# A change to a kernel

A Trainium2 kernel in Tile. Each change is traced through the code before it is run; then its result is given, and at the end why.

## The inputs

From the reference program:

~~~python
D_MODEL = 1024
BATCH = 1
SEQ = 256
DEPTH = 2
RMS_EPS = 1e-6
Q_BLOCK = 128
NEG_INF = -1e30
T5_BUCKETS = 32
T5_MAX_EXACT = T5_BUCKETS // 2
T5_MAX_DISTANCE = 1024
DIFF_HEADS = 4
DIFF_HEAD_DIM = 64
DIFF_QK_WIDTH = DIFF_HEADS * 2 * DIFF_HEAD_DIM
DIFF_V_WIDTH = DIFF_HEADS * 2 * DIFF_HEAD_DIM
MOBA_HEADS = 4
MOBA_HEAD_DIM = 128
MOBA_BLOCK = 256
MOBA_TOPK = 3
MOBA_Q_CHUNK = 32
MOBA_WIDTH = MOBA_HEADS * MOBA_HEAD_DIM
MLA_HEADS = 8
MLA_Q_RANK = 256
MLA_KV_RANK = 128
MLA_NOPE_DIM = 64
MLA_ROPE_DIM = 32
MLA_V_DIM = 64
MLA_WIDTH = MLA_HEADS * MLA_V_DIM
ROPE_THETA = 10000.0
N_BRANCH = 3
BRANCH_WIDTH = 512
N_BIAS_HEADS = DIFF_HEADS + MOBA_HEADS
D_FF = 4 * D_MODEL
IN_SPLITS = (DIFF_QK_WIDTH, DIFF_QK_WIDTH, DIFF_V_WIDTH,
             MOBA_WIDTH, MOBA_WIDTH, MOBA_WIDTH,
             MLA_Q_RANK, MLA_KV_RANK, MLA_ROPE_DIM,
             N_BRANCH * D_MODEL)
IN_OFFSETS = tuple(sum(IN_SPLITS[:i + 1]) for i in range(len(IN_SPLITS) - 1))
def setup_inputs(seed: int = 0) -> dict:
    key = jax.random.key(seed)
    ks = jax.random.split(key, 20)
    def nrm(k, shape, scale):
        return jax.random.normal(k, shape, jnp.float32) * scale
    x = nrm(ks[0], (BATCH, SEQ, D_MODEL), 1.0)
    offsets = jax.random.randint(ks[1], (BATCH, 1), 0, 4096, dtype=jnp.int32)
    positions = offsets + jnp.arange(SEQ, dtype=jnp.int32)[None, :]
    return {
        'x': x,
        'positions': positions,
        'rel_bias': nrm(ks[2], (T5_BUCKETS, N_BIAS_HEADS), 0.5),
        'norm_mix_pre': 1.0 + nrm(ks[3], (DEPTH, D_MODEL), 0.05),
        'norm_mix_post': 1.0 + nrm(ks[4], (DEPTH, D_MODEL), 0.05),
        'norm_mlp_pre': 1.0 + nrm(ks[5], (DEPTH, D_MODEL), 0.05),
        'norm_mlp_post': 1.0 + nrm(ks[6], (DEPTH, D_MODEL), 0.05),
        'w_in': nrm(ks[7], (DEPTH, D_MODEL, D_IN), D_MODEL ** -0.5),
        'diff_lambda': nrm(ks[8], (DEPTH, 4, DIFF_HEAD_DIM), 0.1),
        'diff_subln': 1.0 + nrm(ks[9], (DEPTH, 2 * DIFF_HEAD_DIM), 0.05),
        'mla_q_norm': 1.0 + nrm(ks[10], (DEPTH, MLA_Q_RANK), 0.05),
        'mla_w_uq': nrm(ks[11], (DEPTH, MLA_Q_RANK, MLA_HEADS * (MLA_NOPE_DIM + MLA_ROPE_DIM)), MLA_Q_RANK ** -0.5),
        'mla_kv_norm': 1.0 + nrm(ks[12], (DEPTH, MLA_KV_RANK), 0.05),
        'mla_w_ukv': nrm(ks[13], (DEPTH, MLA_KV_RANK, MLA_HEADS * (MLA_NOPE_DIM + MLA_V_DIM)), MLA_KV_RANK ** -0.5),
        'w_branch': nrm(ks[14], (DEPTH, N_BRANCH, BRANCH_WIDTH, D_MODEL), BRANCH_WIDTH ** -0.5),
        'w_out': nrm(ks[15], (DEPTH, D_MODEL, D_MODEL), D_MODEL ** -0.5),
        'w_up': nrm(ks[16], (DEPTH, D_MODEL, D_FF), D_MODEL ** -0.5),
        'w_down': nrm(ks[17], (DEPTH, D_FF, D_MODEL), D_FF ** -0.5),
    }
def setup_inputs(seed=0):
    import zlib
    import numpy as np
    out = dict(_drawn_inputs(seed))
    spreads = {}
    factors = {'mla_q_norm': 5.9, 'mla_kv_norm': 3.0}
    for name, (base, spread) in spreads.items():
        noise = np.random.default_rng([zlib.crc32(name.encode()), seed]).standard_normal(out[name].shape)
        drawn = base * np.exp(spread * noise) if base else spread * noise
        out[name] = __import__('jax').numpy.asarray(drawn.astype(out[name].dtype))
    for name, factor in factors.items():
        out[name] = (out[name] * factor).astype(out[name].dtype)
    return out
~~~

## The kernel

This version passes the check below.

~~~python
import math
from contextlib import ExitStack
import concourse.bass as bass
import concourse.tile as tile
from concourse import mybir
from concourse.masks import make_identity
from concourse._compat import with_exitstack
F32 = mybir.dt.float32
BF16 = mybir.dt.bfloat16
F32R = mybir.dt.float32r
I32 = mybir.dt.int32
AF = mybir.ActivationFunctionType
OP = mybir.AluOpType
D = 1024
S = 256
DEPTH = 2
KT = D // 128
EPS = 1e-6
NEG = -1e30
D_FF = 4096
OFF = dict(dq=0, dk=512, dv=1024, mq=1536, mk=2048, mv=2560, c=3072, g=3488)
CW = 416
MAGIC = 12582912.0
PI_PARTS = (3.140625, 0.00096893310546875, -1.2814998626708984e-06, 1.979060471057892e-09,
            5.115907697472721e-12)
SIN_COEF = (1.0, -0.1666666716337204, 0.008333330973982811, -0.00019840845197904855,
            2.7524476990947733e-06, -2.3874981991411914e-08)
BUCKET_START = tuple(range(17)) + (21, 27, 35, 46, 59, 77, 99, 128, 166, 216)
@with_exitstack
def trunk(ctx: ExitStack, tc: tile.TileContext, x, positions, rel_bias, norm_mix_pre, norm_mix_post,
          norm_mlp_pre, norm_mlp_post, w_in, diff_lambda, diff_subln, mla_q_norm, mla_w_uq,
          mla_kv_norm, mla_w_ukv, w_branch, w_out, w_up, w_down, onehot, inv_freq, out):
    nc = tc.nc
    PSUM = bass.MemoryType.PSUM
    consts = ctx.enter_context(tc.tile_pool(name="consts", bufs=1))
    raws = ctx.enter_context(tc.tile_pool(name="raws", bufs=5))
    whi = ctx.enter_context(tc.tile_pool(name="whi", bufs=6))
    wlo = ctx.enter_context(tc.tile_pool(name="wlo", bufs=6))
    slab = ctx.enter_context(tc.tile_pool(name="slab", bufs=13))
    souts = ctx.enter_context(tc.tile_pool(name="souts", bufs=6))
    gpool = ctx.enter_context(tc.tile_pool(name="gates", bufs=6))
    work = ctx.enter_context(tc.tile_pool(name="work", bufs=1))
    prep = ctx.enter_context(tc.tile_pool(name="prep", bufs=3))
    small = ctx.enter_context(tc.tile_pool(name="small", bufs=4))
    dram = ctx.enter_context(tc.tile_pool(name="dram", bufs=1, space=bass.MemoryType.DRAM))
    p_acc = ctx.enter_context(tc.tile_pool(name="pacc", bufs=4, space=PSUM))
    p_mm = ctx.enter_context(tc.tile_pool(name="pmm", bufs=2, space=PSUM))
    p_tr = ctx.enter_context(tc.tile_pool(name="ptr", bufs=2, space=PSUM))
    def slab_tile(shape, name):
        return slab.tile(shape, F32, tag="slab", name=name)
    def slab_r(name):
        return slab.tile([128, 2, 2, 256], F32R, tag="slab", name=name)
    def out_r(name):
        return souts.tile([128, 2, 2, 256], F32R, tag="souts", name=name)
    def work_tile(name, tag, n, bufs):
        return work.tile([128, n], F32, tag=tag, name=name, bufs=bufs)
    def prep_tile(name, n=512):
        return prep.tile([128, n], F32, tag="prep", name=name)
    def acc_tile(name):
        return p_acc.tile([128, 512], F32, tag="acc", name=name)
    def mm_tile(name):
        return p_mm.tile([128, 512], F32, tag="mm", name=name)
    def tr_tile(name):
        return p_tr.tile([128, 512], F32, tag="tr", name=name)
    def small_tile(name, n=2, bufs=4):
        return small.tile([128, n], F32, tag=name, name=name, bufs=bufs)
    n_rows = 16 + 16 + 4 + 2 + 2
    rows0 = consts.tile([16, 128], F32, name="rows0")
    rows1 = consts.tile([n_rows - 16, 128], F32, name="rows1")
    nc.scalar.dma_start(rows0, norm_mix_pre.rearrange("l (k p) -> (l k) p", p=128))
    ident = consts.tile([128, 128], F32, name="ident")
    make_identity(nc, ident[:])
    halves = consts.tile([128, 8], F32, name="halves")
    nc.gpsimd.memset(halves, -0.5)
    junk = consts.tile([128, 512], BF16, name="junk")
    nc.scalar.activation(junk[:, :8], halves, AF.Exp)
    x_keep = dram.tile([2, 128, D], F32, name="x_keep")
    def load_x(t, src):
        r = slab_tile([128, D], "x")
        for h in range(2):
            nc.sync.dma_start(r[:, h * 512:(h + 1) * 512], src[:, h * 512:(h + 1) * 512])
        return r
    def more_rows():
        nc.gpsimd.dma_start(rows1[0:16], norm_mlp_pre.rearrange("l (k p) -> (l k) p", p=128))
        nc.gpsimd.dma_start(rows1[16:20], mla_q_norm.rearrange("l (k p) -> (l k) p", p=128))
        nc.gpsimd.dma_start(rows1[20:22], mla_kv_norm)
        nc.gpsimd.dma_start(rows1[22:24], diff_subln)
    cols = consts.tile([128, n_rows], F32, name="cols")
    def setup_cols(rows, at, n):
        p = acc_tile("pcols")
        nc.tensor.transpose(p[:, :n], rows[:], ident[:n, :n])
        nc.vector.tensor_copy(cols[:, at:at + n], p[:, :n])
    def rpow(o, v, n):
        nc.gpsimd.tensor_tensor(o, v, halves[:, :n], op=OP.pow)
    def order_after(i, before):
        tc.add_manual_dep(i.ins, before.ins.name,
                          mybir.DependencyInfo(mybir.DependencyClass.NoSync, mybir.DependencyReason.DATA),
                          reason="issue order of one engine")
    def split(dst_hi, dst_lo, src, quick=False):
        if quick:
            nc.vector.tensor_copy(dst_hi, src)
        else:
            nc.scalar.activation(dst_hi, src, AF.Copy)
        nc.vector.tensor_tensor(dst_lo, src, dst_hi.bitcast(F32), op=OP.subtract)
    def chunk(src, nk, c, name, parts=None, spare=None, quick=False):
        n = nk * c
        raw = raws.tile([128, 1024], F32, tag="raw", name=f"raw_{name}")
        rv = raw[:, :n].rearrange("p (k c) -> p k c", k=nk)
        nc.sync.dma_start(rv, src)
        if spare is None:
            hi = whi.tile([128, 1024], F32R, tag="hi", name=f"hi_{name}")
            lo = wlo.tile([128, 1024], F32R, tag="lo", name=f"lo_{name}")
        else:
            pool, tag = spare
            hi = pool.tile([128, 1024], F32R, tag=tag, name=f"hi_{name}")
            lo = pool.tile([128, 1024], F32R, tag=tag, name=f"lo_{name}")
        if parts is None:
            split(hi[:, :n], lo[:, :n], raw[:, :n], quick)
        else:
            at = 0
            for v in parts(raw):
                m = v.shape[1] * v.shape[2]
                o = [t[:, at:at + m].rearrange("p (a b) -> p a b", a=v.shape[1]) for t in (hi, lo)]
                split(o[0], o[1], v)
                at += m
        return [(hi[:, k * c:(k + 1) * c], lo[:, k * c:(k + 1) * c]) for k in range(nk)]
    def wslice(w2d, k0, nk, c0, c):
        return w2d[k0 * 128:(k0 + nk) * 128, c0:c0 + c].rearrange("(k p) c -> p k c", p=128)
    def load_t(w2d, c0, c, name, kts=KT):
        nk = 1024 // c
        r = []
        for k0 in range(0, kts, nk):
            r += chunk(wslice(w2d, k0, nk, c0, c), nk, c, f"{name}_{k0}")
        return r
    def load_f(w2d, c0, name, kts=KT):
        r = []
        for k0 in range(0, kts, 4):
            r += chunk(wslice(w2d, k0, 4, c0, 256), 4, 256, f"{name}_{k0}")
        return [[(h[:, b * 128:(b + 1) * 128], l[:, b * 128:(b + 1) * 128]) for h, l in r] for b in range(2)]
    def mm3(ps, stat, mov, first, last):
        (sh, sl), (mh, ml) = stat, mov
        i = nc.tensor.matmul(ps, sh, mh, start=first, stop=False)
        nc.tensor.matmul(ps, sh, ml, start=False, stop=False)
        nc.tensor.matmul(ps, sl, mh, start=False, stop=last)
        return i
    def mm_group(ps, stats, movs):
        n = len(stats)
        for i in range(n):
            mm3(ps, stats[i], movs[i], i == 0, i == n - 1)
    def toks(act, t):
        return [(h[:, t * 128:(t + 1) * 128], l[:, t * 128:(t + 1) * 128]) for h, l in act]
    def new_act(name):
        return [slab_r(f"{name}{p}") for p in range(4)]
    def act_views(tiles):
        return [(tiles[k // 2][:, 0, k % 2, :], tiles[k // 2][:, 1, k % 2, :]) for k in range(KT)]
    def transpose_in(tiles, xt, t, wcol):
        for half in range(2):
            p = tr_tile("pin")
            for j in range(4):
                k = half * 4 + j
                tr = nc.tensor.transpose(p[:, j * 128:(j + 1) * 128], xt[:, k * 128:(k + 1) * 128], ident[:])
            f = prep_tile("xt")
            for j in range(4):
                k = half * 4 + j
                ev = nc.scalar.activation(f[:, j * 128:(j + 1) * 128], p[:, j * 128:(j + 1) * 128], AF.Copy,
                                     scale=cols[:, wcol + k:wcol + k + 1])
            for j in range(2):
                h = tiles[half * 2 + j]
                src = f[:, j * 256:(j + 1) * 256].rearrange("p (b s) -> p b s", b=2)
                hi, lo = h[:, 0, :, t * 128:(t + 1) * 128], h[:, 1, :, t * 128:(t + 1) * 128]
                nc.vector.tensor_copy(hi, src)
                nc.vector.tensor_tensor(lo, src, hi.bitcast(F32), op=OP.subtract)
        return tr, ev
    def mean_square(xt, ms, before=None):
        parts = small_tile("msp", 2)
        for h in range(2):
            i = nc.scalar.activation(junk, xt[:, h * 512:(h + 1) * 512], AF.Square, scale=1.0 / 32.0,
                                     accum_out=parts[:, h:h + 1])
            if before is not None:
                order_after(i, before)
        nc.vector.tensor_scalar(ms, parts[:, 0:1], parts[:, 1:2], EPS, op0=OP.add, op1=OP.add)
    def load_post(w, l, before):
        t = slab_tile([128, D], "wpost")
        row = w[l]
        i = nc.scalar.dma_start(t, bass.AP(tensor=row.tensor, offset=row.offset, ap=[[0, 128], [1, D]]))
        order_after(i, before)
        return t
    def post_norm(xt, ps2, wpost, eps_col):
        parts = small_tile("pnp", 2)
        yw = slab_tile([128, D], "yw")
        def weigh(h):
            nc.vector.tensor_tensor(yw[:, h * 512:(h + 1) * 512], ps2[h][:],
                                    wpost[:, h * 512:(h + 1) * 512], op=OP.mult)
        for h in range(2):
            nc.scalar.activation(junk, ps2[h][:], AF.Square, scale=1.0 / 32.0, accum_out=parts[:, h:h + 1])
            if h == 0:
                weigh(0)
        v = small_tile("pnv", 1)
        nc.vector.tensor_scalar(v, parts[:, 0:1], parts[:, 1:2], EPS if eps_col is None else eps_col,
                                op0=OP.add, op1=OP.add)
        q = small_tile("pnq", 1)
        rpow(q, v, 1)
        weigh(1)
        for h in range(2):
            s = slice(h * 512, (h + 1) * 512)
            nc.vector.scalar_tensor_tensor(xt[:, s], yw[:, s], q[:, 0:1], xt[:, s],
                                           op0=OP.mult, op1=OP.add)
    bias = consts.tile([128, 9, 256], F32, name="bias")
    rope_c = consts.tile([128, 2, 32], F32, name="rope_c")
    rope_s = consts.tile([128, 2, 32], F32, name="rope_s")
    lam = consts.tile([128, DEPTH], F32, name="lam")
    subc = consts.tile([128, DEPTH], F32, name="subc")
    def setup_bias():
        oh = prep_tile("oh", 256)[:32]
        nc.gpsimd.dma_start(oh, onehot)
        tab = consts.tile([32, 8], F32, name="tab")
        nc.gpsimd.dma_start(tab, rel_bias)
        p = tr_tile("pbias")
        nc.tensor.matmul(p[:8, :256], tab[:], oh[:], start=True, stop=True)
        cb = prep_tile("cb", 384)[:9]
        nc.gpsimd.memset(cb[:, 0:127], NEG)
        nc.gpsimd.memset(cb[:, 127:384], 0.0)
        nc.vector.tensor_copy(cb[:8, 127:383], p[:8, :256])
        scr = dram.tile([9, 384], F32, name="scr")
        nc.gpsimd.dma_start(scr, cb)
        a = scr[:]
        nc.gpsimd.dma_start(bias, bass.AP(tensor=a.tensor, offset=a.offset,
                                          ap=[[1, 128], [384, 9], [1, 256]]))
    def setup_rope():
        pi = consts.tile([128, 2], I32, name="posi")
        nc.gpsimd.dma_start(pi, positions.rearrange("o (t p) -> p (o t)", p=128))
        fr = consts.tile([128, 16], F32, name="freq")
        nc.gpsimd.dma_start(fr, bass.AP(tensor=inv_freq.tensor, offset=inv_freq.offset, ap=[[0, 128], [1, 16]]))
        pf = consts.tile([128, 2], F32, name="posf")
        nc.vector.tensor_copy(pf, pi)
        def rt(name):
            return consts.tile([128, 64], F32, name=name).rearrange("p (t j f) -> p t j f", t=2, j=2)
        ang, k, z, y, d = rt("ang"), rt("rk"), rt("rz"), rt("ry"), rt("rd")
        V = nc.vector
        for t in range(2):
            for j in range(2):
                V.tensor_scalar(ang[:, t, j, :], fr, pf[:, t:t + 1], None, op0=OP.mult)
        V.tensor_scalar(k[:, :, 0, :], ang[:, :, 0, :], 1.0 / math.pi, MAGIC, op0=OP.mult, op1=OP.add)
        V.tensor_scalar(k[:, :, 1, :], ang[:, :, 1, :], 1.0 / math.pi, 0.5, op0=OP.mult, op1=OP.add)
        V.tensor_scalar(k[:, :, 1, :], k[:, :, 1, :], MAGIC, None, op0=OP.add)
        V.tensor_scalar(k, k, MAGIC, None, op0=OP.subtract)
        V.tensor_scalar(d, k, 0.5, MAGIC, op0=OP.mult, op1=OP.add)
        V.tensor_scalar(d, d, MAGIC, 2.0, op0=OP.subtract, op1=OP.mult)
        V.tensor_tensor(d, k, d, op=OP.subtract)
        V.tensor_tensor(d, d, d, op=OP.mult)
        V.tensor_scalar(d, d, -2.0, 1.0, op0=OP.mult, op1=OP.add)
        V.tensor_scalar(k[:, :, 1, :], k[:, :, 1, :], 0.5, None, op0=OP.subtract)
        for c in PI_PARTS:
            V.scalar_tensor_tensor(ang, k, -c, ang, op0=OP.mult, op1=OP.add)
        V.tensor_tensor(z, ang, ang, op=OP.mult)
        V.tensor_scalar(y, z, SIN_COEF[5], SIN_COEF[4], op0=OP.mult, op1=OP.add)
        for c in SIN_COEF[3::-1]:
            V.tensor_tensor(y, y, z, op=OP.mult)
            V.tensor_scalar(y, y, c, None, op0=OP.add)
        V.tensor_tensor(y, y, ang, op=OP.mult)
        V.tensor_tensor(y, y, d, op=OP.mult)
        V.tensor_copy(rope_c[:, :, 0:16], y[:, :, 1, :])
        V.tensor_copy(rope_c[:, :, 16:32], y[:, :, 1, :])
        V.tensor_scalar(rope_s[:, :, 0:16], y[:, :, 0, :], -1.0, None, op0=OP.mult)
        V.tensor_copy(rope_s[:, :, 16:32], y[:, :, 0, :])
    def setup_lam():
        lv = prep_tile("lamv")
        nc.gpsimd.dma_start(lv, bass.AP(tensor=diff_lambda.tensor, offset=diff_lambda.offset,
                                        ap=[[0, 128], [1, DEPTH * 256]]))
        v4 = lv.rearrange("p (g two d) -> p g two d", two=2, d=64)
        pr = prep_tile("lamp", 256)
        pv = pr.rearrange("p (g d) -> p g d", d=64)
        nc.vector.tensor_tensor(pv, v4[:, :, 0, :], v4[:, :, 1, :], op=OP.mult)
        dots = consts.tile([128, 2 * DEPTH], F32, name="dots")
        nc.vector.tensor_reduce(dots, pv, axis=mybir.AxisListType.X, op=OP.add)
        nc.scalar.activation(dots, dots, AF.Exp)
        for l in range(DEPTH):
            li = 0.8 - 0.6 * math.exp(-0.3 * l)
            nc.vector.tensor_scalar(lam[:, l:l + 1], dots[:, 2 * l:2 * l + 1], dots[:, 2 * l + 1:2 * l + 2], li,
                                    op0=OP.subtract, op1=OP.add)
            nc.vector.tensor_scalar(subc[:, l:l + 1], cols[:, 38 + l:39 + l], -(1.0 - li), None, op0=OP.mult)
    last_exp = [None]
    def softmax(ps, brow):
        e = work_tile("e", "e", 384, 6)
        nm = small_tile("nm", 2, 6)
        sm = small_tile("sm", 2, 6)
        for qt, (c0, c1) in enumerate(((0, 128), (128, 384))):
            row = bias[:, brow, 0:c1 - c0]
            back = bass.AP(tensor=row.tensor, offset=row.offset + c1 - c0 - 1, ap=[row.ap[0], [-1, c1 - c0]])
            nc.vector.tensor_tensor_reduce(out=e[:, c0:c1], in0=ps[:, c0:c1], in1=back,
                                           scale=-1.0, scalar=3e38, op0=OP.add, op1=OP.min,
                                           accum_out=nm[:, qt:qt + 1])
            last_exp[0] = nc.scalar.activation(e[:, c0:c1], e[:, c0:c1], AF.Exp, bias=nm[:, qt:qt + 1],
                                               scale=-1.0, accum_out=sm[:, qt:qt + 1])
        return e, sm
    def scores(q, k):
        ps = acc_tile("sc")
        nc.tensor.matmul(ps[:, 0:128], q[:, 0:128], k[:, 0:128], start=True, stop=True)
        nc.tensor.matmul(ps[:, 128:384], q[:, 128:256], k, start=True, stop=True)
        return ps
    def transpose_p(p):
        ps = tr_tile("ppt")
        for j in range(3):
            nc.tensor.transpose(ps[:, j * 128:(j + 1) * 128], p[:, j * 128:(j + 1) * 128], ident[:])
        pt = work_tile("pt", "pt", 384, 2)
        nc.scalar.activation(pt, ps[:, :384], AF.Copy)
        return pt
    def normalize_p(e, sm):
        rs = small_tile("rs", 2, 6)
        nc.vector.reciprocal(rs, sm)
        nc.vector.tensor_scalar(e[:, 0:128], e[:, 0:128], rs[:, 0:1], None, op0=OP.mult)
        nc.vector.tensor_scalar(e[:, 128:384], e[:, 128:384], rs[:, 1:2], None, op0=OP.mult)
    def av_f(ps, pt, v0, v1):
        nc.tensor.matmul(ps, v0, pt[:, 0:256], start=True, stop=False)
        nc.tensor.matmul(ps[:, 128:256], v1, pt[:, 256:384], start=False, stop=True)
    def load_c(l, k1, n):
        r = []
        for k0 in range(k1, k1 + 2 * n, 2):
            r += chunk(wslice(w_in[l], k0, 2, OFF['c'], CW), 2, CW, f"c{l}_{k0}", quick=l == 0 and k0 < 4)
        return r
    def mixer(l, xs, tiles, wc, before):
        act = act_views(tiles)
        win = w_in[l]
        ms = small_tile("ms", 2, 2)
        rr = small_tile("rr", 2, 2)
        epst = small_tile("epst", 2, 2)
        rb = consts.tile([128, 256], F32, tag="rb", name="rb", bufs=1)
        wc = wc or load_c(l, 0, 4)
        pcs = []
        for t in range(2):
            pc = acc_tile("pc")
            mm_group(pc[:, :CW], toks(act, t), wc)
            pcs.append(pc)
            mean_square(xs[t], ms[:, t:t + 1], before if l == 0 or t else None)
        if l == 0:
            more_rows()
            setup_cols(rows1, 16, n_rows - 16)
        rpow(rr, ms, 2)
        nc.vector.tensor_scalar(epst, ms, EPS, None, op0=OP.mult)
        cq = slab_r("cq")
        ckv = slab_r("ckv")
        rope = work.tile([128, 2, 9, 32], F32, tag="rope", name="rope", bufs=1)
        cns = []
        for t in range(2):
            pc = pcs[t]
            cs = small_tile("cs", 2)
            nc.scalar.activation(junk[:, 0:256], pc[:, 0:256], AF.Square, scale=1.0 / 16.0, accum_out=cs[:, 0:1])
            nc.scalar.activation(junk[:, 256:384], pc[:, 256:384], AF.Square, scale=128.0 ** -0.5,
                                 accum_out=cs[:, 1:2])
            cv = small_tile("cv", 2)
            nc.vector.tensor_scalar(cv, cs, epst[:, t:t + 1], None, op0=OP.add)
            cr = small_tile("cr", 2)
            rpow(cr, cv, 2)
            cn = prep_tile("cn", 384)
            nc.scalar.activation(cn[:, 0:256], pc[:, 0:256], AF.Copy, scale=cr[:, 0:1])
            nc.vector.tensor_scalar(cn[:, 256:384], pc[:, 256:384], cr[:, 1:2], None, op0=OP.mult)
            nc.vector.tensor_scalar(rope[:, t, 8, :], pc[:, 384:416], rr[:, t:t + 1], None, op0=OP.mult)
            cns.append(cn)
        prb = tr_tile("prb")
        for t in range(2):
            nc.tensor.transpose(prb[:, t * 128:(t + 1) * 128], rr[:, t:t + 1].to_broadcast([128, 128]), ident[:])
        nc.vector.tensor_copy(rb, prb[:, :256])
        rb2 = rb[:, None, :].to_broadcast([128, 2, 256])
        def v_proj(off, name):
            w = load_t(win, off, 512, f"{name}{l}")
            v = slab_tile([128, 2, 512], name)
            for t in range(2):
                ps = mm_tile(f"p{name}")
                mm_group(ps[:], toks(act, t), w)
                nc.scalar.activation(v[:, t, :], ps[:], AF.Copy, scale=rr[:, t:t + 1])
            return v
        def qk_proj(off_q, off_k, p, scale, name):
            r = slab_tile([128, 2, 2, 256], f"{name}{p}")
            for j, off in ((0, off_q), (1, off_k)):
                w = load_f(win, off + p * 256, f"{name}{l}{p}{j}")
                ps = mm_tile(f"p{name}")
                for b in range(2):
                    mm_group(ps[:, b * 256:(b + 1) * 256], w[b], act)
                nc.vector.scalar_tensor_tensor(r[:, j], ps.rearrange("p (b s) -> p b s", b=2),
                                               scale if j == 0 else 1.0, rb2, op0=OP.mult, op1=OP.mult)
            return r
        def latents():
            for t in range(2):
                cn = cns[t]
                p = tr_tile("pcn")
                for j in range(3):
                    nc.tensor.transpose(p[:, j * 128:(j + 1) * 128], cn[:, j * 128:(j + 1) * 128], ident[:])
                for j, (dst, b, col) in enumerate(((cq, 0, 32 + 2 * l), (cq, 1, 33 + 2 * l), (ckv, 0, 36 + l))):
                    hi = dst[:, 0, b, t * 128:(t + 1) * 128]
                    lo = dst[:, 1, b, t * 128:(t + 1) * 128]
                    src = p[:, j * 128:(j + 1) * 128]
                    nc.scalar.activation(hi, src, AF.Copy, scale=cols[:, col:col + 1])
                    nc.vector.scalar_tensor_tensor(lo, src, cols[:, col:col + 1], hi.bitcast(F32),
                                                   op0=OP.mult, op1=OP.subtract)
        dv = v_proj(OFF['dv'], "dv")
        dqk = [qk_proj(OFF['dq'], OFF['dk'], p, 0.125, "dqk") for p in range(2)]
        if l == 0:
            setup_bias()
            setup_lam()
            setup_rope()
        latents()
        o_a = []
        for p in range(2):
            ot = out_r(f"oa{p}")
            o_a.append(ot)
            for hh in range(2):
                h = 2 * p + hh
                es, pss = [], []
                for c in range(2):
                    ps = scores(dqk[p][c * 64:(c + 1) * 64, 0, hh, :], dqk[p][c * 64:(c + 1) * 64, 1, hh, :])
                    pss.append(ps)
                    es.append(softmax(ps, h))
                (e1, s1), (e2, s2) = es
                ratio = small_tile("ratio", 2)
                nc.vector.reciprocal(ratio, s2)
                nc.vector.scalar_tensor_tensor(ratio, ratio, lam[:, l:l + 1], s1, op0=OP.mult, op1=OP.mult)
                se = small_tile("se", 2)
                nc.gpsimd.tensor_tensor(se, s1, s1, op=OP.mult)
                nc.gpsimd.tensor_scalar(se, se, EPS, None, op0=OP.mult)
                for qt, sl in ((0, slice(0, 128)), (1, slice(128, 384))):
                    nc.vector.scalar_tensor_tensor(e1[:, sl], e2[:, sl], ratio[:, qt:qt + 1], e1[:, sl],
                                                   op0=OP.mult, op1=OP.subtract)
                pt = transpose_p(e1)
                po = pss[0]
                vs = slice(h * 128, (h + 1) * 128)
                nc.tensor.matmul(po[:, 0:128], pt[:, 0:128], dv[:, 0, vs], start=True, stop=True)
                nc.tensor.matmul(po[:, 128:256], pt[:, 128:256], dv[:, 0, vs], start=True, stop=False)
                nc.tensor.matmul(po[:, 128:256], pt[:, 256:384], dv[:, 1, vs], start=False, stop=True)
                os_ = work_tile("os", "os", 256, 2)
                ss = small_tile("ss", 2)
                for qt in range(2):
                    nc.scalar.activation(os_[:, qt * 128:(qt + 1) * 128], po[:, qt * 128:(qt + 1) * 128], AF.Square,
                                         scale=128.0 ** -0.5, accum_out=ss[:, qt:qt + 1])
                nc.gpsimd.tensor_tensor(ss, ss, se, op=OP.add)
                sr = small_tile("sr", 2)
                rpow(sr, ss, 2)
                for qt in range(2):
                    nc.vector.tensor_scalar(os_[:, qt * 128:(qt + 1) * 128], po[:, qt * 128:(qt + 1) * 128],
                                            sr[:, qt:qt + 1], None, op0=OP.mult)
                pt2 = pss[1]
                for qt in range(2):
                    nc.tensor.transpose(pt2[:, qt * 128:(qt + 1) * 128], os_[:, qt * 128:(qt + 1) * 128], ident[:])
                hi, lo = ot[:, 0, hh, :], ot[:, 1, hh, :]
                nc.scalar.activation(hi, pt2[:, :256], AF.Copy, scale=subc[:, l:l + 1])
                nc.vector.scalar_tensor_tensor(lo, pt2[:, :256], subc[:, l:l + 1], hi.bitcast(F32),
                                               op0=OP.mult, op1=OP.subtract)
        mv = v_proj(OFF['mv'], "mv")
        mqk = [qk_proj(OFF['mq'], OFF['mk'], p, 128.0 ** -0.5, "mqk") for p in range(2)]
        o_b = []
        for p in range(2):
            ot = out_r(f"ob{p}")
            o_b.append(ot)
            for hh in range(2):
                h = 2 * p + hh
                ps = scores(mqk[p][:, 0, hh, :], mqk[p][:, 1, hh, :])
                e, sm = softmax(ps, 4 + h)
                normalize_p(e, sm)
                pt = transpose_p(e)
                vs = slice(h * 128, (h + 1) * 128)
                av_f(ps[:, :256], pt, mv[:, 0, vs], mv[:, 1, vs])
                split_out(ot, hh, ps)
        uq = []
        for k in range(2):
            uq += chunk(mla_w_uq[l][k * 128:(k + 1) * 128, :].rearrange("p (o c) -> p o c", o=1), 1, 768, f"uq{l}{k}",
                        lambda raw: [raw[:, :768].rearrange("p (h c) -> p h c", c=96)[:, :, 0:64],
                                     raw[:, :768].rearrange("p (h c) -> p h c", c=96)[:, :, 64:96]])
        (ukv,) = chunk(mla_w_ukv[l].rearrange("p (o c) -> p o c", o=1), 1, 1024, f"ukv{l}",
                       lambda raw: [raw.rearrange("p (h c) -> p h c", c=128)[:, :, 0:64],
                                    raw.rearrange("p (h c) -> p h c", c=128)[:, :, 64:128]])
        acq = [(cq[:, 0, j, :], cq[:, 1, j, :]) for j in range(2)]
        akv = [(ckv[:, 0, 0, :], ckv[:, 1, 0, :])]
        sc = 96.0 ** -0.5
        lqk = {}
        def sub(pairs, c0, c):
            return [(h[:, c0:c0 + c], lo[:, c0:c0 + c]) for h, lo in pairs]
        prq = mm_tile("prq")
        for t in range(2):
            mm_group(prq[:, t * 256:(t + 1) * 256], toks(acq, t), sub(uq, 512, 256))
        nc.scalar.activation(rope[:, :, 0:8, :], prq.rearrange("p (t h c) -> p t h c", t=2, c=32), AF.Copy)
        rots = []
        for t in range(2):
            ca = rope_c[:, t, None, :].to_broadcast([128, 9, 32])
            s0 = rope_s[:, t, None, 0:16].to_broadcast([128, 9, 16])
            s1 = rope_s[:, t, None, 16:32].to_broadcast([128, 9, 16])
            rot = prep_tile("rot", 288).rearrange("p (h c) -> p h c", c=32)
            rots.append(rot)
            nc.gpsimd.tensor_tensor(rot[:, :, 0:16], rope[:, t, :, 16:32], s0, op=OP.mult)
            nc.gpsimd.tensor_tensor(rot[:, :, 16:32], rope[:, t, :, 0:16], s1, op=OP.mult)
            nc.gpsimd.tensor_tensor(rope[:, t], rope[:, t], ca, op=OP.mult)
            nc.gpsimd.tensor_tensor(rot, rot, rope[:, t], op=OP.add)
        vl = slab_tile([128, 2, 512], "vl")
        for t in range(2):
            pv = mm_tile("pvl")
            mm_group(pv[:], toks(akv, t), sub([ukv], 512, 512))
            nc.scalar.activation(vl[:, t, :], pv[:], AF.Copy)
        prt = tr_tile("prt")
        for t in range(2):
            for g in range(2):
                nc.tensor.transpose(prt[:, g * 256 + t * 128:g * 256 + (t + 1) * 128],
                                    rots[t][:, 4 * g:4 * g + 4, :].rearrange("p h c -> p (h c)"), ident[:])
        prk = tr_tile("prk")
        for t in range(2):
            nc.tensor.transpose(prk[:32, t * 128:(t + 1) * 128], rots[t][:, 8, :], ident[:])
        qr = prep_tile("qr")
        nc.scalar.activation(qr, prt[:], AF.Copy, scale=sc)
        kr = prep_tile("kr", 256)
        nc.vector.tensor_copy(kr[:32], prk[:32, 0:256])
        o_c = []
        for p in range(2):
            g = p
            for par in range(2):
                lqk[g, par] = slab_tile([128, 2, 2, 256], f"lqk{g}{par}")
            pq = mm_tile("pqn")
            for j in range(2):
                mm_group(pq[:, j * 256:(j + 1) * 256], sub(uq, (2 * g + j) * 128, 128), acq)
            pk = mm_tile("pkn")
            for j in range(2):
                mm_group(pk[:, j * 256:(j + 1) * 256], sub([ukv], (2 * g + j) * 128, 128), akv)
            for par in range(2):
                qv = pq[par * 64:(par + 1) * 64].rearrange("p (j s) -> p j s", j=2)
                kv = pk[par * 64:(par + 1) * 64].rearrange("p (j s) -> p j s", j=2)
                nc.scalar.activation(lqk[g, par][0:64, 0], qv, AF.Copy, scale=sc)
                nc.vector.tensor_copy(lqk[g, par][0:64, 1], kv)
            for i in range(4):
                nc.vector.tensor_copy(lqk[g, i % 2][64:96, 0, i // 2, :],
                                      qr[32 * i:32 * i + 32, g * 256:(g + 1) * 256])
            for par in range(2):
                nc.vector.tensor_copy(lqk[g, par][64:96, 1], kr[:32, None, 0:256].to_broadcast([32, 2, 256]))
            ot = out_r(f"oc{p}")
            o_c.append(ot)
            for hh in range(2):
                hs = []
                for par in range(2):
                    qk = lqk[p, par]
                    ps = scores(qk[0:96, 0, hh, :], qk[0:96, 1, hh, :])
                    e, sm = softmax(ps, 8)
                    normalize_p(e, sm)
                    hs.append((4 * p + 2 * hh + par, ps, e))
                po = hs[0][1]
                for par, (h, _, e) in enumerate(hs):
                    pt = transpose_p(e)
                    vs = slice(h * 64, (h + 1) * 64)
                    av_f(po[par * 64:(par + 1) * 64, :256], pt, vl[:, 0, vs], vl[:, 1, vs])
                split_out(ot, hh, po)
        sig_after = last_exp[0]
        branches = [[(o[j // 2][:, 0, j % 2, :], o[j // 2][:, 1, j % 2, :]) for j in range(4)] for o in (o_a, o_b, o_c)]
        gs = {}
        for d in range(4):
            if d % 2 == 0:
                gt2 = [gpool.tile([128, 2, 512], F32, tag="g", name="g") for _ in range(3)]
            for b in range(3):
                w = load_f(win, OFF['g'] + b * D + d * 256, f"g{l}{b}{d}")
                pg = mm_tile("pg")
                for j in range(2):
                    mm_group(pg[:, j * 256:(j + 1) * 256], w[j], act)
                gt = gt2[b][:, d % 2, :]
                nc.vector.tensor_tensor(gt.rearrange("p (b s) -> p b s", b=2), pg.rearrange("p (b s) -> p b s", b=2),
                                        rb2, op=OP.mult)
                gs[b, d] = gt
        mixed = new_act("mixed")
        for d in range(4):
            m = None
            for b in range(3):
                i = nc.scalar.activation(gs[b, d], gs[b, d], AF.Sigmoid)
                order_after(i, sig_after)
                w = load_f(w_branch[l, b], d * 256, f"br{l}{b}{d}", kts=4)
                pb = acc_tile("pb")
                for j in range(2):
                    mm_group(pb[:, j * 256:(j + 1) * 256], w[j], branches[b])
                r = prep_tile("br")
                nc.vector.tensor_tensor(r, pb[:], gs[b, d], op=OP.mult)
                if m is None:
                    m = r
                else:
                    nc.gpsimd.tensor_tensor(m, m, r, op=OP.add)
            mv_ = m.rearrange("p (b s) -> p b s", b=2)
            nc.scalar.activation(mixed[d][:, 0], mv_, AF.Copy)
            nc.vector.tensor_tensor(mixed[d][:, 1], mv_, mixed[d][:, 0].bitcast(F32), op=OP.subtract)
        wpost = load_post(norm_mix_post, l, sig_after)
        mact = act_views(mixed)
        xs = [load_x(t, x[0, t * 128:(t + 1) * 128, :] if l == 0 else x_keep[t]) for t in range(2)]
        return out_proj(l, w_out[l], mact, wpost, xs)
    def split_out(ot, b, po):
        nc.scalar.activation(ot[:, 0, b], po[:, :256], AF.Copy)
        nc.vector.tensor_tensor(ot[:, 1, b], po[:, :256], ot[:, 0, b].bitcast(F32), op=OP.subtract)
    HELD = 5
    def acc_rows(acc, act, w, t, h, first, last):
        wh = (w[0][:, h * 512:(h + 1) * 512], w[1][:, h * 512:(h + 1) * 512])
        return mm3(acc[:], toks([act], t)[0], wh, first, last)
    def finish(accs, held, xs, wpost, eps_cols, nxt, wcol, stored=None):
        for t in range(2):
            for h in range(2):
                for i, (k, w, a) in enumerate(held):
                    m = acc_rows(accs[t][h], a, w, t, h, k == 0, i == len(held) - 1)
                    if t == 1 and h == 1 and i == 0 and nxt is not None:
                        order_after(m, tr)
                if t == 1 and h == 0 and nxt is not None:
                    tr, _ = transpose_in(nxt, xs[0], 0, wcol)
            post_norm(xs[t], accs[t], wpost, eps_cols[t])
            if stored is not None:
                for h in range(2):
                    nc.sync.dma_start(stored[t][:, h * 512:(h + 1) * 512], xs[t][:, h * 512:(h + 1) * 512])
        if nxt is not None:
            return transpose_in(nxt, xs[1], 1, wcol)[1]
    def out_proj(l, w2d, act, wpost, xs):
        tiles = new_act("h2")
        accs = [[acc_tile(f"po{t}{h}") for h in range(2)] for t in range(2)]
        held = []
        for k in range(KT):
            spare = (gpool, "g") if KT - HELD <= k < KT - HELD + 3 else None
            (w,) = chunk(wslice(w2d, k, 1, 0, D), 1, D, f"wo{l}_{k}", spare=spare)
            if k < KT - HELD:
                for t in range(2):
                    for h in range(2):
                        acc_rows(accs[t][h], act[k], w, t, h, k == 0, False)
            else:
                held.append((k, w, act[k]))
        ev = finish(accs, held, xs, wpost, [None, None], tiles, 16 + l * KT)
        return xs, tiles, ev
    def mlp(l, xs, tiles, before):
        act = act_views(tiles)
        ms = small_tile("ms2", 2, 2)
        ep = small_tile("ep", 2, 2)
        GN = D_FF // 512
        wu = w_up[l]
        us = {}
        relus = []
        def up(g):
            us[g] = [out_r(f"u{p}") for p in range(2)]
            if g == 0:
                w = load_t(wu, 0, 512, f"up{l}")
                for t in range(2):
                    ps = mm_tile("pu")
                    mm_group(ps[:], toks(act, t), w)
                    r = prep_tile("r")
                    relus.append(nc.scalar.activation(r, ps[:], AF.Relu))
                    nc.gpsimd.tensor_tensor(r, r, r, op=OP.mult)
                    pt = tr_tile("put")
                    for j in range(4):
                        nc.tensor.transpose(pt[:, j * 128:(j + 1) * 128], r[:, j * 128:(j + 1) * 128], ident[:])
                    for p in range(2):
                        hi = us[g][p][:, 0, :, t * 128:(t + 1) * 128]
                        lo = us[g][p][:, 1, :, t * 128:(t + 1) * 128]
                        src = pt[:, p * 256:(p + 1) * 256].rearrange("p (b s) -> p b s", b=2)
                        nc.scalar.activation(hi, src, AF.Copy)
                        nc.vector.tensor_tensor(lo, src, hi.bitcast(F32), op=OP.subtract)
                    mean_square(xs[t], ms[:, t:t + 1], before if t else None)
                return
            for p in range(2):
                w = load_f(wu, g * 512 + p * 256, f"up{l}{g}{p}")
                ps = mm_tile("pu")
                for j in range(2):
                    mm_group(ps[:, j * 256:(j + 1) * 256], w[j], act)
                r = prep_tile("r")
                nc.scalar.activation(r, ps[:], AF.Relu)
                rv = r.rearrange("p (b s) -> p b s", b=2)
                hi, lo = us[g][p][:, 0], us[g][p][:, 1]
                nc.scalar.activation(hi, rv, AF.Square)
                nc.gpsimd.tensor_tensor(r, r, r, op=OP.mult)
                nc.vector.tensor_tensor(lo, rv, hi.bitcast(F32), op=OP.subtract)
        accs = []
        held = []
        wd = w_down[l]
        def down(g):
            if not accs:
                accs.extend([acc_tile(f"pd{t}{h}") for h in range(2)] for t in range(2))
            for j in range(4):
                k = g * 4 + j
                n = k - (D_FF // 128 - HELD)
                spare = (gpool, "g") if 0 <= n < 3 else (slab, "slab") if n == 3 else None
                (w,) = chunk(wslice(wd, k, 1, 0, D), 1, D, f"wd{l}_{k}", spare=spare)
                a = (us[g][j // 2][:, 0, j % 2, :], us[g][j // 2][:, 1, j % 2, :])
                if n < 0:
                    for t in range(2):
                        for h in range(2):
                            acc_rows(accs[t][h], a, w, t, h, k == 0, False)
                else:
                    held.append((k, w, a))
        up(0)
        nc.vector.tensor_tensor(ep, ms, ms, op=OP.mult)
        nc.vector.tensor_scalar(ep, ep, EPS, None, op0=OP.mult)
        wpost = load_post(norm_mlp_post, l, relus[0])
        for g in range(1, GN):
            up(g)
            down(g - 1)
        down(GN - 1)
        nxt = new_act("h") if l + 1 < DEPTH else None
        stored = ([x_keep[t] for t in range(2)] if l + 1 < DEPTH
                  else [out[0, t * 128:(t + 1) * 128, :] for t in range(2)])
        ev = finish(accs, held, xs, wpost, [ep[:, t:t + 1] for t in range(2)], nxt, (l + 1) * KT, stored)
        return xs, nxt, ev
    xs = [slab_tile([128, D], "x") for _ in range(2)]
    def load_half(t, h):
        nc.sync.dma_start(xs[t][:, h * 512:(h + 1) * 512], x[0, t * 128:(t + 1) * 128, h * 512:(h + 1) * 512])
    load_half(0, 0)
    wc = load_c(0, 0, 1)
    load_half(0, 1)
    wc += load_c(0, 2, 1)
    load_half(1, 0)
    load_half(1, 1)
    wc += load_c(0, 4, 2)
    tiles = new_act("h")
    setup_cols(rows0, 0, 16)
    for t in range(2):
        _, ev = transpose_in(tiles, xs[t], t, 0)
    for l in range(DEPTH):
        xs, tiles, ev = mixer(l, xs, tiles, wc if l == 0 else None, ev)
        xs, tiles, ev = mlp(l, xs, tiles, ev)
_INS = ['x', 'positions', 'rel_bias', 'norm_mix_pre', 'norm_mix_post', 'norm_mlp_pre', 'norm_mlp_post',
        'w_in', 'diff_lambda', 'diff_subln', 'mla_q_norm', 'mla_w_uq', 'mla_kv_norm', 'mla_w_ukv',
        'w_branch', 'w_out', 'w_up', 'w_down']
def kernel(**inputs):
    import numpy as _np
    import concourse.bacc as _bacc
    import concourse.tile as _tile
    from concourse import mybir as _mybir
    from concourse.bass_utils import run_bass_kernel_spmd as _run
    onehot = _np.zeros((32, 256), _np.float32)
    for i in range(256):
        onehot[max(b for b, s in enumerate(BUCKET_START) if s <= i), i] = 1.0
    inv_freq = _np.float32(10000.0) ** (-_np.arange(16, dtype=_np.float32) * _np.float32(2.0) / _np.float32(32.0))
    nc = _bacc.Bacc("TRN2", target_bir_lowering=False, num_devices=1)
    arrays, args = {}, []
    for name in _INS + ['onehot', 'inv_freq']:
        a = {'onehot': onehot, 'inv_freq': inv_freq}.get(name)
        if a is None:
            a = _np.ascontiguousarray(inputs[name])
        arrays[f"in_{name}_dram"] = a
        args.append(nc.dram_tensor(f"in_{name}_dram", a.shape, _mybir.dt.from_np(a.dtype), kind="ExternalInput").ap())
    args.append(nc.dram_tensor("out_0_dram", (1, S, D), F32, kind="ExternalOutput").ap())
    with _tile.TileContext(nc, schedule_with_timeline_sim=True) as tc:
        trunk(tc, *args)
    r = _run(nc, [arrays], core_ids=[0])
    return r.results[0]["out_0_dram"]
~~~

## The check

Each version is built for the chip and then run in the instruction-level simulator with its race detector on. The run must end, and the outputs must be finite and agree with the reference within bounds. A version can fail by a data race, a semaphore race, a deadlock, NaN or inf, wrong values, a read of memory that it has not written, or a refusal by the build. The simulator fills memory that was never written with NaN and refuses most reads of bytes that still belong to an earlier tile. Tile gives a tile its slot at its first write; tiles of one tag take their slots in the order in which the code first writes them, while other ready work may be reordered; a deadlock over slots is found when the kernel is built.

## Change 1, to the kernel above

~~~diff
--- before.py
+++ after.py
@@ -146,13 +146,25 @@
     def mm_group(ps, stats, movs):
         n = len(stats)
         for i in range(n):
-            mm3(ps, stats[i], movs[i], i == 0, i == n - 1)
+            mm3(ps, stats[i][:2], movs[i][:2], i == 0, i == n - 1)
+    def mm_wide(ps, stats, movs):
+        n = len(stats)
+        main = ps[:, 0:256]
+        for i in range(n):
+            (sh, sl), (mh, _, mhl) = stats[i], movs[i]
+            nc.tensor.matmul(ps.rearrange("p (b s) -> p b s", b=2), sh, mhl, start=i == 0, stop=False)
+            nc.tensor.matmul(main, sl, mh, start=False, stop=i == n - 1)
+    def add_wide(o, ps):
+        nc.scalar.activation(o, ps[:, 256:512], AF.Copy)
+        nc.vector.tensor_tensor(o, ps[:, 0:256], o, op=OP.add)
     def toks(act, t):
-        return [(h[:, t * 128:(t + 1) * 128], l[:, t * 128:(t + 1) * 128]) for h, l in act]
+        return [(a[0][:, t * 128:(t + 1) * 128], a[1][:, t * 128:(t + 1) * 128]) for a in act]
+    def both(tile, b):
+        return tile[:, 0, b, :], tile[:, 1, b, :], tile[:, :, b, :]
     def new_act(name):
         return [slab_r(f"{name}{p}") for p in range(4)]
     def act_views(tiles):
-        return [(tiles[k // 2][:, 0, k % 2, :], tiles[k // 2][:, 1, k % 2, :]) for k in range(KT)]
+        return [both(tiles[k // 2], k % 2) for k in range(KT)]
     def transpose_in(tiles, xt, t, wcol):
         for half in range(2):
             p = tr_tile("pin")
@@ -373,10 +385,12 @@
             r = slab_tile([128, 2, 2, 256], f"{name}{p}")
             for j, off in ((0, off_q), (1, off_k)):
                 w = load_f(win, off + p * 256, f"{name}{l}{p}{j}")
-                ps = mm_tile(f"p{name}")
+                s = prep_tile("sum")
                 for b in range(2):
-                    mm_group(ps[:, b * 256:(b + 1) * 256], w[b], act)
-                nc.vector.scalar_tensor_tensor(r[:, j], ps.rearrange("p (b s) -> p b s", b=2),
+                    ps = mm_tile(f"p{name}")
+                    mm_wide(ps, w[b], act)
+                    add_wide(s[:, b * 256:(b + 1) * 256], ps)
+                nc.vector.scalar_tensor_tensor(r[:, j], s.rearrange("p (b s) -> p b s", b=2),
                                                scale if j == 0 else 1.0, rb2, op0=OP.mult, op1=OP.mult)
             return r
         def latents():
@@ -648,15 +662,15 @@
                 return
             for p in range(2):
                 w = load_f(wu, g * 512 + p * 256, f"up{l}{g}{p}")
-                ps = mm_tile("pu")
+                r = prep_tile("r")
                 for j in range(2):
-                    mm_group(ps[:, j * 256:(j + 1) * 256], w[j], act)
-                r = prep_tile("r")
-                nc.scalar.activation(r, ps[:], AF.Relu)
+                    ps = mm_tile("pu")
+                    mm_wide(ps, w[j], act)
+                    add_wide(r[:, j * 256:(j + 1) * 256], ps)
+                nc.vector.scalar_tensor_tensor(r, r, 0.0, r, op0=OP.max, op1=OP.mult)
                 rv = r.rearrange("p (b s) -> p b s", b=2)
                 hi, lo = us[g][p][:, 0], us[g][p][:, 1]
-                nc.scalar.activation(hi, rv, AF.Square)
-                nc.gpsimd.tensor_tensor(r, r, r, op=OP.mult)
+                nc.scalar.activation(hi, rv, AF.Copy)
                 nc.vector.tensor_tensor(lo, rv, hi.bitcast(F32), op=OP.subtract)
         accs = []
         held = []
~~~

### Trace

1. The diff, hunk by hunk.
 - `mm_group` slices `stats[i][:2]` and `movs[i][:2]`.
 - New `mm_wide` uses all 512 columns of one PSUM bank; new `add_wide` folds the two halves into SBUF.
 - `toks` indexes `a[0]`, `a[1]`; new `both` returns three views; `act_views` now returns triples.
 - `qk_proj`: adds one `prep` tile `s` per j and uses two `mm` tiles per j instead of one.
 - `up(g)` for g ≥ 1: `r` (tag `prep`) is written by `add_wide`, with two `mm` tiles per p. Relu is done by a DVE max/mult, and hi by Copy. The GpSimd square goes.

2. Do all consumers of `act_views` survive triples? `mm_group` slices both lists, so the gate call `mm_group(pg[...], w[j], act)` unpacks into pairs in `mm3`. `acc_rows` calls `mm3` directly, but with `toks([act], t)[0]`, which is a pair, and with `wh`, a pair. The held entries `(k, w, act[k])` pass through the same `toks`. In `down`, `a` is a pair, and `toks` takes that too. `acq`, `akv` and `branches` stay pairs, and `sub` iterates only over pairs. `mm_wide` unpacks `(sh, sl), (mh, _, mhl)`; its callers pass `load_f` pairs and `act` triples, so each unpack has the right arity.

3. Shape of the wide operand. A `slab_r` tile is `[128, 2, 2, 256]`, laid out as (hi/lo, b, s). `tile[:, :, b, :]` is `[128, 2, 256]` with steps 512 and 1: 256 hi columns followed by 256 lo columns. The output `ps.rearrange("p (b s) -> p b s", b=2)` has the same shape over 512 fp32 = 2 KiB, one bank. The moving count is 512, which the Trainium skill gives as the limit for all dtypes. Partitions come from dim 0 alone in both views. The stationary `sh` is 128×128 F32R as before. Could a 3-D moving AP be refused? The skill describes operands as start plus step/num pairs in several dimensions, so the later dims are element steps, as here.

4. Accumulation in one bank, KT = 8 trips.
 - i = 0: the wide matmul has `start=True`, clears the bank's bits, then writes and sets all 512 columns: hi·hi in 0:256 and hi·lo in 256:512. Next `main` gets `sl·mh` with start False, where the bits are set, so it adds.
 - i = 4: both matmuls add.
 - i = 7: wide adds, `main` adds with stop True.
 Does the second start disturb anything? Only i = 0 starts, and each b has its own `mm_tile`, hence its own bank. The former layout put both b in one bank, with the second start coming after the first group had finished; that arrangement is gone from these two places.
 The upper half's final matmul carries stop False. The skill measures `last_mm` as having no effect, and `av_f` already leaves columns 0:128 without a stopping matmul before `split_out` reads them.

5. Is the sum complete? Lower = sh·mh + sl·mh, upper = sh·ml. `add_wide` gives their total, the same three products as `mm3`. The rounding differs only by one fp32 add.

6. `add_wide` ordering. ACT writes `o` from `ps[:, 256:512]`; DVE reads `ps[:, 0:256]` and `o`, writing `o`. Two engines touch one bank, but the DVE instruction reads the `o` that ACT wrote, a tracked read-after-write, so they cannot overlap. PE to ACT and PE to DVE are tracked on the same tile. DVE has one PSUM input, the other in SBUF, and the output is fp32 SBUF. In-place use has identical patterns. No operand goes to GpSimd from PSUM.

7. `prep` slots, three of them. Layer 0 first-write order is xt ×4, cn0, cn1, then the new sum ×4, then oh, cb, lamv, lamp, then the mqk sums. The two cn tiles stay live until `latents()`, which follows `dqk` in the code.
 Do the sums block on them? Sum 0 takes the third slot, freed by the last xt, whose readers are the split instructions of `transpose_in`. It is released by the `scalar_tensor_tensor` that reads it. That instruction needs `rb`, made from `prb`, a `tr` tile independent of `prep`. Sum 1 then takes the same slot, and so on to sum 3. One live sum at a time is enough, so two held cn tiles do not close a cycle.

8. After sum 3, oh takes the slot. cb waits for the bias matmul's read of oh, or for a cn. lamp needs lamv alive, so it needs a cn slot, freed by the transposes in `latents()`. Could `latents()` wait behind lamp? It uses `tr` PSUM, `cols`, cq and ckv, none of which come from lamp, and ready work may be reordered past a waiting tile. That shape existed before; the sums precede it and wait on nothing in it. The mqk sums come after lamp and depend only on projections. Later, rot ×2, qr and kr need four tiles: kr's slot comes from a rot after its transposes `prt`/`prk`, which need neither qr nor kr.

9. `mm` slots, two of them. In `qk_proj`, b = 0 and b = 1 take one each. j = 1, b = 0 reuses the first after its `add_wide`, which needs only the current `s`. A wait for `s` ends with the previous j's DVE instruction, which reads `s` and not PSUM. No circular wait arises. In `up`, p = 0 uses both, p = 1 reuses them; r tiles have three `prep` slots and at most a couple are live.

10. Initialization of `s` and `r`. Each is filled by two `add_wide` calls, columns 0:256 and 256:512, before the full-width read. `r[:, j]` in `qk_proj` gets `[128, 2, 256]` from `s.rearrange`, matching `rb2`. Every byte is written.

11. Relu squared. `scalar_tensor_tensor(r, r, 0.0, r, op0=OP.max, op1=OP.mult)` computes max(r, 0)·r: r² for positive, zero for negative. Formerly hi = Square(relu) and r = relu²; now hi = Copy(r²) rounded to F32R, and lo = r² − hi. The values agree. The removed GpSimd instruction took its own wait with it; lo now reads the DVE-written `rv` and the ACT-written hi, both tracked. Both SBUF inputs start at partition 0, so no quadrant mismatch exists.

12. `up(0)` keeps `mm_group(ps[:], toks(act, t), w)` with pairs, and `relus[0]` is still set there for `load_post`. SBUF growth is nil, since `s` uses the existing `prep` tag at its existing size. PSUM remains 4 + 2 + 2 = 8 banks.

13. Weighing. No fault followed from any place. The riskiest new access is the wide accumulation mixed with the half-width one; `start=i == 0` on the 512-column matmul sets every column before `main` adds. Second is the new `prep` use between cn and `latents()`, closed by the single-sum lifetime ending at the `scalar_tensor_tensor`. Some doubt remains on builder acceptance of the strided F32R moving operand. The forecast is a pass.

Verdict before the run: it passes the check (chance of passing: 88 in 100).

### Result

The version passed the check. It also gave the right result on a Trainium2 chip.

## Why change 1 passed

A near version deadlocked:

~~~text
DeadlockException: Deadlock detected!
Tile sum_398 (needed by I-418, InstTensorTensor from kernel.py::160) is waiting for a slot of tag 'prep' of pool 'prep' (bufs=3); all of that tag's slots are held by cn_289, cn_300, wide_416.
Tile pdqk_453 (needed by I-454, InstMatmult from kernel.py::155) is waiting for a slot of tag 'mm' of pool 'pmm' (bufs=2); all of that tag's slots are held by pdqk_399, pdqk_419.
Tile hi_mv0_0_897 (needed by I-899, InstActivation from kernel.py::103) is waiting for a slot of tag 'hi' of pool 'whi' (bufs=6); all of that tag's slots are held by hi_dqk001_0_442, hi_dqk001_4_448, hi_dqk010_0_497, hi_dqk010_4_503, hi_dqk011_0_551, hi_dqk011_4_557.
[cut]
~~~

From that version to this one:

~~~diff
--- before.py
+++ after.py
@@ -156,7 +156,6 @@
             nc.tensor.matmul(main, sl, mh, start=False, stop=i == n - 1)
     def add_wide(o, ps):
-        t = prep_tile("wide", 256)
-        nc.scalar.activation(t, ps[:, 256:512], AF.Copy)
-        nc.vector.tensor_tensor(o, ps[:, 0:256], t, op=OP.add)
+        nc.scalar.activation(o, ps[:, 256:512], AF.Copy)
+        nc.vector.tensor_tensor(o, ps[:, 0:256], o, op=OP.add)
     def toks(act, t):
         return [(a[0][:, t * 128:(t + 1) * 128], a[1][:, t * 128:(t + 1) * 128]) for a in act]
~~~

The change could most easily have broken on slots of tag `prep`, which has `bufs=3`. During layer 0's `qk_proj`, `cn0` and `cn1` are both written before the projections and are not released until the transposes in `latents()`, which come later in the code. One slot is left for everything `qk_proj` draws from `prep`.

In this version that is one tile at a time: `s`. `add_wide` uses no tile of its own: `nc.scalar.activation(o, ps[:, 256:512], AF.Copy)` puts the upper half straight into `o`, a slice of `s`, and the next line adds the lower half in place. The `scalar_tensor_tensor` into `r[:, j]` then releases `s`.

The near version held the upper half in `t = prep_tile("wide", 256)`. Its ACT write comes before the first write of `s`, so `wide_416` took the third slot. The message shows the rest: `sum_398`, needed by the InstTensorTensor of `add_wide`, waits while `cn_289`, `cn_300` and `wide_416` hold all three slots, and `wide_416` is released only after that same instruction reads it. The waits for `mm` and `hi` slots likely follow from it.

The rule, from the code and the message: tiles of one tag that must be live together may not exceed `bufs`.

The trace in hindsight. Step 7 decided it: two cn tiles held until `latents()`, one sum live at a time; step 10's halves fill `s` completely. One false reason stands in step 5: "The rounding differs only by one fp32 add" is wrong, since the hi·lo products now sum in their own columns over the eight trips, so the partial sums round differently as well; the outputs still agreed within the bounds. Step 8's "cb waits for the bias matmul's read of oh, or for a cn" is loose, not false. Counts recomputed: 4 xt, 2 cn, 4 sums before `latents()` in layer 0, 8 banks, 512 columns; all hold. Step 13 ranked the accumulation above the `prep` use; the near version's message shows the slots were the tighter place. The result settles the doubt on the strided F32R moving operand: the build accepted it and the chip gave the right result.

To carry over. When a helper that draws a tile from a shared tag is called while other tiles of that tag stay live, count the tiles that one instruction needs together, plus those held for later code that cannot be reordered ahead of that instruction, against `bufs`.
